# Transformer layers: four attention variants, gated mixing and product-key expert retrieval

A Trainium2 kernel in raw Bass, and a series of changes to it. Each change is traced through the code, then its result is given.

The kernel runs its phases (several attention heads, feed-forward tiles, gating, expert retrieval and expert evaluation) on one core with hand-placed semaphores. Every counted instruction raises a `Counter`, whose tickets `needs` turns into `wait_ge`. A `fori` body is traced once, and a ticket made inside it waits for `t.value + t.loop.i * t.coef`, where the per-pass increments come from an earlier build. Matmuls write eight PSUM banks, Vector and Scalar read them into SBUF, Pool handles some elementwise work and DMA issue, and `barrier` makes the four compute engines wait for all main counters. In `scatter`, Pool and Vector build one-hot factors `B` and `A`, the Tensor engine multiplies them, Scalar copies the product into `G[half]`, and Pool stores it to DRAM.

## The inputs

The reference program's inputs, by name, type and shape:

~~~text
x: float32 [1, 512, 1024]
attn_norm: float32 [2, 1024]
ffn_norm: float32 [2, 1024]
ev_w_in: float32 [1, 1024, 2840]
ev_cmp_pos_k: float32 [1, 32, 64]
ev_cmp_pos_v: float32 [1, 32, 64]
ev_cmp_w_k: float32 [1, 2048, 64]
ev_cmp_w_v: float32 [1, 2048, 64]
ev_w_out: float32 [1, 1024, 1024]
od_w_in: float32 [1, 1024, 3088]
od_b_f: float32 [1, 16]
od_w_out: float32 [1, 1024, 1024]
ffn_w_in: float32 [2, 1024, 5632]
ffn_conv_w: float32 [2, 3, 2816]
ffn_conv_b: float32 [2, 2816]
ffn_w_out: float32 [2, 2816, 1024]
final_norm: float32 [1024]
c_2: float32 [1, 1024]
ctx_2: float32 [1, 256, 1024]
c_ctx_2: float32 [1024]
ada_w_2: float32 [1, 1024, 6144]
ada_b_2: float32 [1, 6144]
norm1_g_2: float32 [1, 1024]
norm2_g_2: float32 [1, 1024]
w_in_2: float32 [1, 1024, 4608]
na_rpb_2: float32 [1, 8, 15, 31]
gm_ln_g_2: float32 [1, 512]
gm_ws_2: float32 [1, 8, 128, 128]
gm_bs_2: float32 [1, 8, 128]
w_proj_a_2: float32 [1, 512, 1024]
w_proj_b_2: float32 [1, 512, 1024]
w_out_2: float32 [1, 1024, 1024]
peer_wq_2: float32 [1, 1024, 2048]
peer_keys_2: float32 [1, 8, 2, 128, 128]
peer_u_2: float32 [1, 16384, 1024]
peer_v_2: float32 [1, 16384, 1024]
final_g_2: float32 [1024]
~~~

## The kernel

This version passes the check below. Parts that the changes do not touch are left out, as marked.

~~~python
from contextlib import ExitStack, contextmanager
import numpy as np
import concourse.bass as bass
from concourse import mybir
F32 = mybir.dt.float32
F32R = mybir.dt.float32r
BF16 = mybir.dt.bfloat16
U32 = mybir.dt.uint32
ALU = mybir.AluOpType
ACT = mybir.ActivationFunctionType
AX = mybir.AxisListType
P = 128
D = 1024
KT = D // P
T = 512
TT = T // P
DH = 64
FF = 2816
FFT = FF // P
FFH = FFT // 2
N_CMP = 31
CMP_LEN = 32
CTX = 256
CTT = CTX // P
N_ADA = 6 * KT
HK = 128
PEER_GROUPS = 16
TOK_BATCH = 32
N_BATCH = T // TOK_BATCH
SCALE = 0.125
NEG = -1e30
EPS = 1e-6
COLS = {}
# ... lines 34 to 39 left out
N_COLS = _at
TABS = {}
_at = 0
for _name, _n in (("cos", T), ("sin", T), ("cos_cmp", 32), ("sin_cmp", 32), ("perm", P), ("ident", P),
                  ("causal_neg", P), ("strict_t", P), ("tri", P), ("win_neg", DH), ("cmp_neg", TT * 32),
                  ("iota", P), ("iota16", 16)):
    TABS[_name] = _at
    _at += _n
N_TABS = _at
class Loop:
    def __init__(self, i, name, deltas):
        self.i, self.name, self.deltas = i, name, deltas
class Ticket:
    def __init__(self, sem, value, coef=0, loop=None):
        self.sem, self.value, self.coef, self.loop = sem, value, coef, loop
class Program:
    def __init__(self, nc, deltas):
        self.nc, self.deltas, self.found = nc, deltas, {}
        self.loop = None
        self.counters = []
        self.stack = ExitStack()
        self.waited = {}
        self.gates = {e.engine: self.stack.enter_context(nc.semaphore(n)) for n, e in (("dve_gate", nc.vector), ("pool_gate", nc.gpsimd))}
        self.pe, self.dve, self.act, self.pool = (Counter(self, n) for n in ("pe_done", "dve_done", "act_done", "pool_done"))
    def needs(self, engine, *tickets):
        for t in tickets:
            if t is None:
                continue
            if isinstance(t, (list, tuple)):
                self.needs(engine, *t)
                continue
            assert t.loop is None or t.loop is self.loop, "a ticket of a loop that has ended"
            if t.value <= 0 and t.coef == 0:
                continue
            key = (engine.engine, t.sem, t.loop.name if t.loop else None)
            assert t.value > 0, "a wait on a register's value has to be positive from the first pass on"
            if self.waited.get(key, 0) >= t.value:
                continue
            self.waited[key] = t.value
            engine.wait_ge(t.sem, t.value + t.loop.i * t.coef if t.loop and t.coef else t.value)
    def needs_first(self, engine, *tickets):
        self.needs(engine, *tickets)
        if self.loop:
            engine.sem_inc(self.gates[engine.engine], 1)
    @contextmanager
    def fori(self, name, n):
        start = [(c, c.n) for c in self.counters]
        deltas = self.deltas.get(name, {})
        self.waited = {}
        with self.nc.Fori(0, n) as i:
            self.loop = Loop(i, name, deltas)
            yield i
        self.found[name] = {c.name: c.n - s for c, s in start}
        self.loop = None
        self.waited = {}
        for c, s in start:
            c.n = s + n * (c.n - s)
    def delta(self, name):
        return self.loop.deltas.get(name, 0) if self.loop else 0
class Counter:
    def __init__(self, prog, name, step=1):
        self.prog, self.name, self.step, self.n = prog, name, step, 0
        self.sem = prog.stack.enter_context(prog.nc.semaphore(name))
        prog.counters.append(self)
    def did(self, ins):
        self.n += 1
        ins.then_inc(self.sem, self.step)
        return self.now()
    def now(self, back=0):
        p = self.prog
        return Ticket(self.sem, (self.n - back) * self.step, p.delta(self.name) * self.step, p.loop)
def run_together(*gens):
    live = [[g, k] for g, k in gens]
    while live:
        for entry in list(live):
            for _ in range(entry[1]):
                try:
                    next(entry[0])
                except StopIteration:
                    live.remove(entry)
                    break
def program(nc, io, deltas):
    pr = Program(nc, deltas)
    top = pr.stack
    needs, PE, DVE, AC, PO = pr.needs, pr.pe, pr.dve, pr.act, pr.pool
    te, ve, sc, gp, sy = nc.tensor, nc.vector, nc.scalar, nc.gpsimd, nc.sync
    def sb(stack, name, shape, dt=F32):
        return stack.enter_context(nc.sbuf_tensor(name, shape, dt))
    bank = [top.enter_context(nc.psum_tensor(f"bank{b}", [P, 512], F32)) for b in range(8)]
    lin = bank[0:2]
    s_bank, t_bank, o_bank, x_bank = bank[2:4], bank[4:6], bank[6], bank[7]
    WMAX = FFH * P
# ... lines 132 to 142 left out
    w_in = [top.enter_context(nc.semaphore(f"weights_in{s}")) for s in range(2)]
# ... lines 144 to 153 left out
    def load_weights():
        unit, at = 0, {"w8": 0, "w11": 0}
        def fetch(src, k, unit_base, row, after):
            slot = (unit_base + k) % 2
            if after is not None:
                sy.wait_ge(lo_done.sem, after)
            n = io[src].shape[2]
            sy.dma_start(w_raw[slot][:, 0:n], io[src][row, :, :].rearrange("a p n -> p (a n)") if not isinstance(row, int)
                         else io[src][row]).then_inc(w_in[slot], 16)
        for src, n in plan:
            done = 0
# ... lines 165 to 206 left out
    def h_unit(b, **kw):
        return unit(b, [(slice(0, T), [(k, h_hi[:, k, :], h_lo[:, k, :]) for k in range(KT)])], **kw)
    def now(gen):
        while True:
            try:
                next(gen)
            except StopIteration as e:
                return e.value
    def everything():
        return [c.now() for c in (PE, DVE, AC, PO, used, lo_done, hi_done, *lin_act, *lin_dve)]
    def all_but_pe():
        return [c.now() for c in (DVE, AC, PO, *lin_act, *lin_dve)]
    def barrier():
        t = everything()
        for e in (te, ve, sc, gp):
            needs(e, t)
    def split(hi, lo, src, *before):
        needs(sc, *before)
        a = AC.did(sc.activation(hi, src, ACT.Copy))
        needs(ve, *before)
        needs(ve, a)
        return DVE.did(ve.tensor_tensor(lo, src, hi, ALU.subtract))
    def col(name, k=0, n=1):
        return cols[:, COLS[name] + k:COLS[name] + k + n]
    def dma_in(name, dst, src, engine=None):
        c = Counter(pr, name, 16)
        return c.did((engine or sc).dma_start(dst, src))
# ... lines 234 to 238 left out
    t_ones = PO.did(gp.memset(ones[:, :], 1.0))
    def rstd_of(stack, tag, sums, n, denom, ready, mean_sq=None):
        v, y0, t1, y = (sb(stack, f"{tag}_{s}", [P, n]) for s in ("v", "y0", "t1", "y"))
        needs(ve, ready)
# ... lines 243 to 259 left out
        return y, DVE.did(ve.tensor_tensor(y[:, :], y0[:, :], t1[:, :], ALU.mult))
    def column_sums(stack, tag, src, tiles, n, out, square, ready):
        if square:
            sq = [sb(stack, f"{tag}_sq{s}", [P, n]) for s in range(2)]
# ... lines 264 to 273 left out
        return freed[(tiles - 1) % 2]
    def norm(tag, src, n, gain, shift, hi, lo, ready):
        with ExitStack() as st:
            needs(te, t_ones, everything())
# ... lines 278 to 290 left out
    def norm_plain(tag, gain):
        with ExitStack() as st:
            needs(te, everything())
            s = column_sums(st, tag, x, KT, T, bank[2][:, :], True, None)
            rstd, r = rstd_of(st, tag, bank[2][:, :], T, D, s)
            needs(ve, r)
            for k in range(KT):
                DVE.did(ve.scalar_tensor_tensor(x[:, k, :], x[:, k, :], gain(k), rstd[:, :], ALU.mult, ALU.mult))
            barrier()
# ... lines 300 to 307 left out
            def step(j, dst, bias):
                t = now(unit(j, [(slice(0, 2), [(k, c_hi[:, k, :], c_lo[:, k, :]) for k in range(KT)])], before=(r,)))
                needs(ve, t, t_cols)
                lin_dve[j].did(ve.tensor_scalar(dst, lin[j][:, 0:2], bias, None, ALU.add))
# ... lines 312 to 331 left out
    def out_proj(name, hi, lo, gain=None):
        with pr.fori(name, KT // 2) as i:
            out_units(i, hi, lo, gain)
    def to_natural(vT, v_nat, s, tiles, ready, freed, reader=None):
        needs(te, ready, freed, t_ident)
        for j in range(tiles):
            a = te.transpose(s[:, j * P:(j + 1) * P], vT[:, j * P:(j + 1) * P], ident[:, :])
        a = PE.did(a)
        needs(sc, a)
        return (reader or AC).did(sc.activation(v_nat, s[:, 0:tiles * P].rearrange("p (j d) -> p j d", j=tiles), ACT.Copy))
    def softmax_rows(S, Pm, width, small, k, scale, ready, guard=False, gate=None):
        mx, nm, rs, rc = (small[:, 4 * k + c:4 * k + c + 1] for c in range(4))
        needs(ve, ready)
# ... lines 345 to 371 left out
    def nsa_phase(st, o_hi, o_lo):
# ... lines 373 to 388 left out
        def project(dst):
            b = used.n % 2
            t = now(h_unit(b))
            needs(sc, t)
            return lin_act[b].did(sc.activation(dst, lin[b][:, :], ACT.Copy))
# ... lines 394 to 455 left out
        PT = [[sb(st, f"nsa_pt{hh}{b}", [P, TT, P]) for b in range(3)] for hh in range(2)]
        small = [sb(st, f"nsa_small{hh}", [P, 12]) for hh in range(2)]
        q_ready = [None, None]
        def project_q(s, entry):
            b = used.n % 2
            t = yield from h_unit(b)
            needs(sc, t, *entry)
            a = lin_act[b].did(sc.activation(raw[:, :], lin[b][:, :], ACT.Copy))
            yield
            q_ready[s] = rope(q[s][:, :], raw[:, :], T, cos, sin, x_bank[:, :], a, entry)
        def head(hh, s, gate, entry):
            rows = slice(hh * DH, hh * DH + DH)
            S, Tb, sm = s_bank[hh], t_bank[hh], small[hh]
            last_pv = entry
            for i in range(TT):
                kw = (i + 1) * P
                ready = []
                s_read = last_pv
                for b, (key, w) in enumerate(((kc, N_CMP), (keys[0], kw), (keys[1], kw))):
                    needs(te, q_ready[s], s_read, t_kc)
                    a = PE.did(te.matmul(S[:, 0:w], q[s][rows, i * P:(i + 1) * P], key[rows, 0:w], start=True, stop=True))
                    yield
                    needs(ve, a, t_cneg, t_neg, last_pv)
                    part = S[:, 0:w] if b == 0 else S[:, i * P:(i + 1) * P]
                    a = DVE.did(ve.tensor_tensor(part, part, cneg[:, i, 0:w] if b == 0 else neg[:, :], ALU.add))
                    needs(sc, last_pv)
                    yield
                    p_ready, s_read = softmax_rows(S[:, 0:w], Pm[hh][b][:, 0:w], w, sm, b, SCALE, a, b == 0, gates[:, i, gate(hh, b)])
                    ready.append(p_ready)
                    yield
                t_read = last_pv
                for b, w in enumerate((N_CMP, kw, kw)):
                    needs(te, ready[b], t_read)
                    for j in range(0, w, P):
                        n = min(P, w - j)
                        a = te.transpose(Tb[0:n, j:j + P], Pm[hh][b][:, j:j + n], ident[:, :])
                    a = PE.did(a)
                    needs(sc, a, last_pv)
                    n = min(P, w)
                    t_read = AC.did(sc.activation(PT[hh][b][0:n, 0:(w + P - 1) // P, :],
                                                  Tb[0:n, 0:max(w, P)].rearrange("p (j q) -> p j q", q=P), ACT.Copy))
                    yield
                needs(te, t_read, t_vc, *entry)
                out = o_bank[rows, i * P:(i + 1) * P]
                te.matmul(out, vc[0:N_CMP, rows], PT[hh][0][0:N_CMP, 0, :], start=True, stop=False)
                for b in range(2):
                    for j in range(i + 1):
                        a = te.matmul(out, vals[b][:, j, rows], PT[hh][b + 1][:, j, :], start=False, stop=(b == 1 and j == i))
                last_pv = [PE.did(a)]
                yield
        def pair_out(pair):
            return split(o_hi[:, pair, :], o_lo[:, pair, :], o_bank[:, :], PE.now())
        with pr.fori("nsa", 2) as i:
# ... lines 509 to 511 left out
            def gate(s):
                return lambda hh, b: bass.ds((i * 2 + s) * 3 + (12 * hh + b), 1)
            run_together((head(0, 0, gate(0), entry), 1), (head(1, 0, gate(0), entry), 1), (project_q(1, entry), 1))
            t = pair_out(bass.ds(i * 2 + 4, 1))
            run_together((head(0, 1, gate(1), [t]), 1), (head(1, 1, gate(1), [t]), 1))
            pair_out(bass.ds(i * 2 + 5, 1))
    def project_pair(bufs, s, entry):
        q, k, v, vT = bufs
        for dst in (q[s], k[s], vT):
            b = used.n % 2
            t = yield from h_unit(b)
            needs(sc, t, *entry)
            a = lin_act[b].did(sc.activation(dst[:, :], lin[b][:, :], ACT.Copy))
            yield
        return to_natural(vT, v[s][:, :, :], lin[b], TT, a, a, lin_act[b])
    def stick_phase(st, o_hi, o_lo):
# ... lines 528 to 532 left out
        tri = sb(st, "tri", [P, P])
        t_strict = dma_in("strict_in", strict[:, :], tabs("strict_t", P))
        t_tri = dma_in("tri_in", tri[:, :], tabs("tri", P))
        work = [[sb(st, f"sb_{nm}{hh}", [P, T]) for nm in ("t", "ls", "lk", "a")] for hh in range(2)]
        later = [sb(st, f"sb_later{hh}", [P, T]) for hh in range(2)]
        ready = [None, None]
        def project(s, entry):
            ready[s] = yield from project_pair((q, k, v, vT), s, entry)
        def head(hh, s, entry):
            rows = slice(hh * DH, hh * DH + DH)
            tt, ls, lk, aw = work[hh]
            Z, A = s_bank[hh], t_bank[hh]
            prev = entry
            for n, j in enumerate(reversed(range(TT))):
                lo = j * P
                w = slice(lo, T)
                needs(te, ready[s], *prev)
                a = PE.did(te.matmul(Z[:, w], k[s][rows, lo:lo + P], q[s][rows, w], start=True, stop=True))
                yield
                needs(sc, a, *prev)
                z_abs = b = AC.did(sc.activation(tt[:, w], Z[:, w], ACT.Abs, scale=SCALE))
                needs(sc, b)
                b = AC.did(sc.activation(tt[:, w], tt[:, w], ACT.Exp, scale=-1.0))
                yield
                needs(sc, b)
                b = AC.did(sc.activation(tt[:, w], tt[:, w], ACT.Ln, bias=1.0))
                needs(ve, z_abs, *prev)
                c = DVE.did(ve.tensor_scalar(ls[:, w], Z[:, w], SCALE, 0.0, ALU.mult, ALU.min))
                yield
                needs(ve, b, c)
                c = DVE.did(ve.tensor_tensor(ls[:, w], ls[:, w], tt[:, w], ALU.subtract))
                needs(ve, c)
                c = DVE.did(ve.scalar_tensor_tensor(lk[:, w], Z[:, w], -SCALE, ls[:, w], ALU.mult, ALU.add))
                yield
                needs(gp, c, t_strict)
                m = PO.did(gp.tensor_tensor(lk[:, lo:lo + P], lk[:, lo:lo + P], strict[:, :], ALU.mult))
                needs(te, m, t_tri)
                a = te.matmul(A[:, w], tri[:, :], lk[:, w], start=True, stop=(n == 0))
                if n:
                    a = te.matmul(A[:, lo + P:T], ones[:, :], later[hh][:, lo + P:T], start=False, stop=True)
                a = PE.did(a)
                pr.needs_first(gp, m, a)
                if n:
                    PO.did(gp.tensor_copy(later[hh][:, lo:lo + P], lk[:, lo:lo + P]))
                    m2 = PO.did(gp.tensor_tensor(later[hh][:, lo + P:T], later[hh][:, lo + P:T], lk[:, lo + P:T], ALU.add))
                else:
                    m2 = PO.did(gp.tensor_copy(later[hh][:, w], lk[:, w]))
                yield
                needs(ve, a)
                c = DVE.did(ve.tensor_tensor(ls[:, w], A[:, w], ls[:, w], ALU.add))
                needs(sc, c)
                b = AC.did(sc.activation(aw[:, w], ls[:, w], ACT.Exp))
                yield
                needs(gp, b)
                m3 = PO.did(gp.tensor_tensor(aw[:, lo:lo + P], aw[:, lo:lo + P], strict[:, :], ALU.mult))
                needs(te, b, m3)
                a = te.matmul(o_bank[rows, lo:lo + P], v[s][:, j, rows], aw[:, lo:lo + P], start=(n == 0), stop=False)
                if n:
                    a = te.matmul(o_bank[rows, lo + P:T], v[s][:, j, rows], aw[:, lo + P:T], start=False, stop=(j == 0))
                a = PE.did(a)
                prev = [a, m2, m3]
                yield
        def pair_out(pair):
            return split(o_hi[:, pair, :], o_lo[:, pair, :], o_bank[:, :], PE.now())
        with pr.fori("stick", 2) as i:
            entry = everything()
            now(project(0, entry))
            run_together((head(0, 0, entry), 1), (head(1, 0, entry), 1), (project(1, entry), 1))
            t = pair_out(bass.ds(i * 2, 1))
            run_together((head(0, 1, [t]), 1), (head(1, 1, [t]), 1))
            pair_out(bass.ds(i * 2 + 1, 1))
    def ffn_phase(layer):
        with ExitStack() as st:
# ... lines 606 to 612 left out
            def hidden_tile(f, dst, then=KT):
                base = COLS["conv_w"] + layer * 3 * FFT
                tap = lambda n: cols[:, bass.ds(f + (base + n * FFT), 1)]
                bias = cols[:, bass.ds(f + (COLS["conv_b"] + layer * FFT), 1)]
                before = [DVE.now(), AC.now()]
                t = now(h_unit(0))
# ... lines 619 to 650 left out
    def fox_phase(st, o_hi, o_lo):
# ... lines 652 to 661 left out
        PT = [[sb(st, f"fx_pt{hh}{b}", [P, TT, P]) for b in range(2)] for hh in range(2)]
# ... lines 663 to 685 left out
        def project(s, entry):
            ready[s] = yield from project_pair((q, k, v, vT), s, entry)
        def head(hh, s, pick, entry):
            rows = slice(hh * DH, hh * DH + DH)
            needs(ve, t_cum, t_ident, *entry)
            c = DVE.did(ve.tensor_scalar(row[rows, :], cum[rows, :], pick(hh), None, ALU.mult))
            Tb, sm = t_bank[hh], small[hh]
            S = s_bank[hh]
            s_free, pt_free, t_free = list(entry), [None, None], list(entry)
            for i in range(TT):
                kw = (i + 1) * P
                Pb, PTb = Pm[hh][i % 2], PT[hh][i % 2]
                needs(te, ready[s], c, *s_free)
                te.matmul(S[:, 0:kw], q[s][rows, i * P:(i + 1) * P], k[s][rows, 0:kw], start=True, stop=False)
                a = PE.did(te.matmul(S[:, 0:kw], ones[rows, :], row[rows, 0:kw], start=False, stop=True))
                yield
                needs(ve, a, t_neg)
                diag = S[:, i * P:(i + 1) * P]
                a = DVE.did(ve.tensor_tensor(diag, diag, neg[:, :], ALU.add))
                needs(sc, pt_free[i % 2], *entry)
                yield
                pd, s_read = softmax_rows(S[:, 0:kw], Pb[:, 0:kw], kw, sm, i % 2, SCALE, a)
                s_free = [s_read]
                yield
                needs(te, pd, *t_free)
                for j in range(i + 1):
                    a = te.transpose(Tb[:, j * P:(j + 1) * P], Pb[:, j * P:(j + 1) * P], ident[:, :])
                a = PE.did(a)
                needs(sc, a, pt_free[i % 2], *entry)
                b = AC.did(sc.activation(PTb[:, 0:i + 1, :], Tb[:, 0:kw].rearrange("p (j q) -> p j q", q=P), ACT.Copy))
                t_free = [b]
                yield
                needs(te, b, *entry)
                for j in range(i + 1):
                    a = te.matmul(o_bank[rows, i * P:(i + 1) * P], v[s][:, j, rows], PTb[:, j, :], start=(j == 0), stop=(j == i))
                pt_free[i % 2] = PE.did(a)
                yield
        def pair_out(pair):
            return split(o_hi[:, pair, :], o_lo[:, pair, :], o_bank[:, :], PE.now())
        def pick(pair):
            return lambda hh: ident[hh * DH:hh * DH + DH, bass.ds(pair * 2 + (hh + hh * DH), 1)]
# ... lines 727 to 741 left out
    NK = T + CTX
    NKT = NK // P
    def neighbour_phase(st, y_hi, y_lo):
# ... lines 745 to 759 left out
        PT = [sb(st, f"na_pt{hh}", [P, NKT, P]) for hh in range(2)]
# ... lines 761 to 765 left out
        def project(s, pair, entry):
            needs(sc, *entry)
            t = bias_in[s].did(sc.dma_start(bias[s][:, :, :], io["bias"][pair].rearrange("a p (d c) -> p (a d) c", c=DH)))
            for n, dst in enumerate((q[s], k[s], vT)):
                b = used.n % 2
                xb = x_bank[:, (n - 1) * CTX:n * CTX] if n else None
                more = [(xb, [(kk, hc_hi[:, kk, :], hc_lo[:, kk, :]) for kk in range(KT)])] if n else []
                a = yield from unit(b, [main] + more, before=[*entry, xb_read[0]])
                needs(sc, a)
                a = lin_act[b].did(sc.activation(dst[:, 0:T], lin[b][:, :], ACT.Copy))
                if n:
                    xb_read[0] = a = AC.did(sc.activation(dst[:, T:NK], xb, ACT.Copy))
                yield
            a1 = to_natural(vT, v[s][:, 0:TT, :], lin[b], TT, [a, lin_act[b].now()], None, lin_act[b])
            xb_read[0] = a2 = to_natural(vT[:, T:NK], v[s][:, TT:NKT, :], x_bank, CTT, a, None)
            yield
            needs(ve, t, t_win)
            b_ready[s] = DVE.did(ve.tensor_tensor(bias[s][:, :, :], bias[s][:, :, :],
                                                  win[:, :].unsqueeze(1).to_broadcast([P, 28, DH]), ALU.add))
            ready[s] = [a1, a2]
        def head(hh, s, entry):
            rows = slice(hh * DH, hh * DH + DH)
            S, Tb = s_bank[hh], t_bank[hh]
            last = list(entry)
            for i in range(TT):
                needs(te, ready[s], *last)
                lhs = q[s][rows, i * P:(i + 1) * P]
                te.matmul(S[:, :], lhs, k[s][rows, 0:T], start=True, stop=True)
                a = PE.did(te.matmul(Tb[:, 0:CTX], lhs, k[s][rows, T:NK], start=True, stop=True))
                yield
                needs(ve, a, b_ready[s], *last)
                e0 = 14 * hh + 6 - 2 * i
                c = DVE.did(ve.scalar_tensor_tensor(sc_sb[hh][:, 0:T], S[:, :], SCALE,
                                                    bias[s][:, e0:e0 + 8, :].rearrange("p d c -> p (d c)"), ALU.mult, ALU.add))
                needs(sc, a, *last)
                b = AC.did(sc.activation(sc_sb[hh][:, T:NK], Tb[:, 0:CTX], ACT.Copy, scale=SCALE))
                yield
                pd, _ = softmax_rows(sc_sb[hh][:, :], Pm[hh][:, :], NK, small[hh], 0, 1.0, [b, c])
                yield
                needs(te, pd, c, b)
                for j in range(TT):
                    te.transpose(Tb[:, j * P:(j + 1) * P], Pm[hh][:, j * P:(j + 1) * P], ident[:, :])
                for j in range(CTT):
                    a = te.transpose(S[:, j * P:(j + 1) * P], Pm[hh][:, T + j * P:T + (j + 1) * P], ident[:, :])
                a = PE.did(a)
                needs(sc, a, *last)
                AC.did(sc.activation(PT[hh][:, 0:TT, :], Tb[:, :].rearrange("p (j q) -> p j q", q=P), ACT.Copy))
                b = AC.did(sc.activation(PT[hh][:, TT:NKT, :], S[:, 0:CTX].rearrange("p (j q) -> p j q", q=P), ACT.Copy))
                yield
                needs(te, b)
                for j in range(NKT):
                    a = te.matmul(o_bank[rows, i * P:(i + 1) * P], v[s][:, j, rows], PT[hh][:, j, :], start=(j == 0), stop=(j == NKT - 1))
                last = [PE.did(a)]
                yield
        def pair_out(pair):
            return split(y_hi[:, pair, :], y_lo[:, pair, :], o_bank[:, :], PE.now())
        with pr.fori("neighbour", 2) as i:
            entry = everything()
            ready[:], b_ready[:], xb_read[:] = [None, None], [None, None], [None]
            now(project(0, bass.ds(i * 2, 1), entry))
            run_together((head(0, 0, entry), 1), (head(1, 0, entry), 1), (project(1, bass.ds(i * 2 + 1, 1), [*entry, *everything()]), 1))
            t = pair_out(bass.ds(i * 2, 1))
            run_together((head(0, 1, [t]), 1), (head(1, 1, [t]), 1))
            pair_out(bass.ds(i * 2 + 1, 1))
        barrier()
    CT = 4
    def gating_phase(st, y_hi, y_lo):
        gv = sb(st, "gv", [P, CT, T])
        u = sb(st, "gu", [P, CT, T])
        vn = sb(st, "vn", [P, TT, CT * P])
        wsT = sb(st, "wsT", [P, 8, P])
        bs = sb(st, "bs", [P, CT, P])
        t_ws = dma_in("ws_in", wsT[:, :, :], io["ws"])
        t_bs = dma_in("bs_in", bs[:, :, :], io["bs"])
        for name, dst in (("gv", gv), ("gu", u)):
            with pr.fori(name, CT // 2) as i:
                for j in range(2):
                    t = now(h_unit(j))
                    needs(sc, t)
                    lin_act[j].did(sc.activation(dst[:, bass.ds(i * 2 + j, 1), :], lin[j][:, :], ACT.Gelu_apprx_tanh))
        barrier()
        with ExitStack() as s2:
            mean = sb(s2, "ln_mean", [P, T])
            s = column_sums(s2, "ln1", gv, CT, T, bank[2][:, :], False, None)
            needs(ve, s)
            a = DVE.did(ve.tensor_scalar(mean[:, :], bank[2][:, :], 1.0 / (CT * P), None, ALU.mult))
# ... lines 852 to 869 left out
            for k in range(CT):
                b = s_bank[k % 2]
                needs(te, t_vn, t_ws, r, done[k % 2])
                for g2 in range(2):
                    for n in range(TT):
                        c = te.matmul(b[g2 * DH:(g2 + 1) * DH, n * P:(n + 1) * P], vn[:, n, k * P + g2 * DH:k * P + (g2 + 1) * DH],
                                      wsT[:, 2 * k + g2, :], start=True, stop=True)
                c = PE.did(c)
# ... lines 878 to 884 left out
    def merge_phase(st, a_hi, a_lo, b_hi, b_lo, m_hi, m_lo):
# ... lines 886 to 888 left out
        with pr.fori("merge", KT // 2) as i:
            free = [DVE.now(), AC.now()]
            for j in range(2):
# ... lines 892 to 899 left out
                needs(ve, t, s, lin_act[0].now(), lin_act[1].now())
                c = lin_dve[b].did(ve.tensor_tensor(ga[:, :], lin[b][:, :], ga[:, :], ALU.mult))
                d = DVE.did(ve.tensor_tensor(gb[:, :], x_bank[:, :], gb[:, :], ALU.mult))
                needs(ve, c, d, *free)
                d = DVE.did(ve.tensor_tensor(m[:, :], ga[:, :], gb[:, :], ALU.add))
                dst = bass.ds(i * 2 + j, 1)
                free = [split(m_hi[:, dst, :], m_lo[:, dst, :], m[:, :], d)]
        barrier()
    mod_flat = mod[:, :, :].rearrange("p a c -> p (a c)")
    H8 = 8
    K16 = 16
    G_TOK = 16
    G_BATCH = T // G_TOK
    g_dram = nc.dram_tensor("expert_weights", (G_BATCH, P, HK, G_TOK), F32).ap()
    def top16(vals, index, src, work, ready):
        first = pr.needs_first
        first(ve, ready)
        a = DVE.did(ve.max(vals[0], src))
        first(ve, a)
        DVE.did(ve.max_index(index[0], vals[0], src))
        a = DVE.did(ve.match_replace(work, vals[0], src, -3e38))
        first(ve, a)
        a = DVE.did(ve.max(vals[1], work))
        first(ve, a)
        return DVE.did(ve.max_index(index[1], vals[1], work))
    def peer_phase():
        with ExitStack() as st:
            gT = sb(st, "gT", [P, T])
            iT = sb(st, "iT", [P, T])
            jT = sb(st, "jT", [P, T])
            with ExitStack() as s2:
                retrieve(s2, gT, iT, jT)
                barrier()
            with ExitStack() as s2:
                scatter(s2, gT, iT, jT)
                barrier()
        with ExitStack() as st:
            experts(st)
            barrier()
    def retrieve(st, gT, iT, jT):
        keysT = sb(st, "keysT", [P, 16, P])
        t_keys = dma_in("keys_in", keysT[:, :, :], io["keys"])
        iota16 = sb(st, "iota16", [P, K16])
        t_iota = dma_in("iota16_in", iota16[:, :], tabs("iota16", K16))
        qT = [sb(st, f"pq{j}", [P, T]) for j in range(2)]
        s_sb = [sb(st, f"ps{j}", [P, TT, P]) for j in range(2)]
# ... lines 946 to 950 left out
        with pr.fori("keys", 8) as i:
            before = [DVE.now(), PE.now(), AC.now()]
            for j in range(2):
# ... lines 954 to 957 left out
                for n in range(TT):
                    a = te.matmul(t_bank[j][:, n * P:(n + 1) * P], qT[j][:, n * P:(n + 1) * P],
                                  keysT[:, bass.ds(i * 2 + j, 1), :], start=True, stop=True)
                a = PE.did(a)
                needs(sc, a)
# ... lines 963 to 966 left out
            needs(ve, a)
            DVE.did(ve.tensor_copy(vals[:, :, bass.ds(i * 2, 2), :], two_v[:, :, :, :]))
            DVE.did(ve.tensor_copy(index[:, :, bass.ds(i * 2, 2), :], two_i[:, :, :, :]))
        barrier()
        cand = sb(st, "cand", [P, H8, K16, K16])
# ... lines 972 to 979 left out
        with pr.fori("combine", TT) as i:
            needs(ve, everything(), t_iota)
            mine = bass.ds(i, 1)
            v4 = vals[:, mine, :, :].rearrange("p a (h c) k -> p (a h) c k", c=2)
            first = v4[:, :, 0, :].unsqueeze(3).to_broadcast([P, H8, K16, K16])
            second = v4[:, :, 1, :].unsqueeze(2).to_broadcast([P, H8, K16, K16])
            a = DVE.did(ve.tensor_tensor(cand[:, :, :, :], first, second, ALU.add))
            DVE.did(ve.tensor_copy(idxf[:, :, :, :].rearrange("p h c k -> p (h c) k"), index[:, mine, :, :].rearrange("p a c k -> p (a c) k")))
            for h in range(H8):
# ... lines 989 to 1000 left out
            c = DVE.did(ve.tensor_tensor(g3, g3, rs[:, :].unsqueeze(2).to_broadcast([P, H8, K16]), ALU.mult))
            for half in range(2):
                if half == 0:
                    c = DVE.did(ve.tensor_scalar(part[:, :, :], pos[:, :, :], 4, None, ALU.logical_shift_right))
                else:
# ... lines 1006 to 1010 left out
                c = DVE.did(ve.tensor_tensor(o3, partf[:, :, :].rearrange("p h k -> p (h k)").unsqueeze(2).to_broadcast([P, HK, K16]),
                                             iota16[:, :].unsqueeze(1).to_broadcast([P, HK, K16]), ALU.is_equal))
                needs(ve, c)
                c = DVE.did(ve.tensor_tensor(oh[:, :, :, :], oh[:, :, :, :],
                                             idxf[:, :, half, :].unsqueeze(2).to_broadcast([P, H8, K16, K16]), ALU.mult))
                needs(ve, c)
                c = DVE.did(ve.tensor_reduce(res[:, 1 + half, :], o3, AX.X, ALU.add))
                needs(ve, c)
            needs(te, c)
            for n in range(3):
                a = te.transpose(t_bank[0][:, n * P:(n + 1) * P], res[:, n, :], ident[:, :])
            a = PE.did(a)
            needs(sc, a)
            for n, dst in enumerate((gT, iT, jT)):
                AC.did(sc.activation(dst[:, bass.ds(i * P, P)], t_bank[0][:, n * P:(n + 1) * P], ACT.Copy))
    def scatter(st, gT, iT, jT):
        iota = sb(st, "iota", [P, P])
        A = [sb(st, f"oneA{b}", [P, 4, P]) for b in range(4)]
        B = [sb(st, f"oneB{b}", [P, 4, P]) for b in range(4)]
        j_now = sb(st, "j_now", [P, 2 * G_TOK])
        G = [sb(st, f"G{b}", [P, HK, G_TOK]) for b in range(2)]
        banks = s_bank + t_bank
        out = [Counter(pr, f"G_dma{b}", 16) for b in range(2)]
        t_iota = [out[b].did(gp.dma_start(iota[:, b * DH:(b + 1) * DH], tabs("iota", P)[:, b * DH:(b + 1) * DH])) for b in range(2)]
        needs(ve, t_iota)
        needs(gp, t_iota)
        with pr.fori("scatter", G_BATCH // 2) as i:
            pe_t = [PE.now(3 - b) for b in range(4)]
            act_t = [AC.now(3 - b) for b in range(4)]
            pr.needs_first(gp, PO.now())
            b = PO.did(gp.tensor_copy(j_now[:, :], jT[:, bass.ds(i * 2 * G_TOK, 2 * G_TOK)]))
            pr.needs_first(gp, b)
            for half in range(2):
                needs(sc, out[half].now())
                for grp in range(4):
                    pr.needs_first(gp, pe_t[grp])
                    for n in range(4):
                        k = half * G_TOK + grp * 4 + n
                        b = PO.did(gp.tensor_scalar(B[grp][:, n, :], iota[:, :], j_now[:, k:k + 1], None, ALU.is_equal))
                    needs(ve, pe_t[grp])
                    for n in range(4):
                        tok = bass.ds(i * 2 * G_TOK + (half * G_TOK + grp * 4 + n), 1)
                        a = DVE.did(ve.tensor_scalar(A[grp][:, n, :], iota[:, :], iT[:, tok], gT[:, tok], ALU.is_equal, ALU.mult))
                    needs(te, a, b, act_t[grp])
                    for n in range(4):
                        c = te.matmul(banks[grp][:, n * P:(n + 1) * P], B[grp][:, n, :], A[grp][:, n, :], start=True, stop=True)
                    pe_t[grp] = PE.did(c)
                    needs(sc, pe_t[grp])
                    act_t[grp] = AC.did(sc.activation(G[half][:, :, grp * 4:grp * 4 + 4],
                                                      banks[grp][:, :].rearrange("p (t i) -> p i t", t=4), ACT.Copy))
                needs(gp, act_t[3])
                out[half].did(gp.dma_start(g_dram[bass.ds(i * 2 + half, 1), :, :, :].rearrange("a p i t -> (a p) i t"), G[half][:, :, :]))
        state["g_written"] = [c.now() for c in out]
    def experts(st):
        Gin = sb(st, "Gin", [P, G_BATCH, H8, G_TOK])
        af = [sb(st, f"af{j}", [P, T]) for j in range(2)]
        e_hi = sb(st, "e_hi", [P, KT, T], F32R)
        e_lo = sb(st, "e_lo", [P, KT, T], F32R)
        g_in = Counter(pr, "G_in", 16)
        needs(gp, state["g_written"])
        def group(i, last):
            before = everything()
            needs(gp, before)
            t_g = g_in.did(gp.dma_start(Gin[:, :, :, :].rearrange("p b i t -> p b (i t)"),
                                        g_dram[:, :, bass.ds(i * H8, H8), :].rearrange("b p i t -> p b (i t)")))
            for j in range(KT):
                b = j % 2
# ... lines 1078 to 1080 left out
                needs(ve, a, t_g, before)
                c = DVE.did(ve.tensor_tensor(af[b][:, :].rearrange("p (b t) -> p b t", t=G_TOK),
                                             af[b][:, :].rearrange("p (b t) -> p b t", t=G_TOK), Gin[:, :, j, :], ALU.mult))
                if j == 0:
                    fr = [None, None]
# ... lines 1086 to 1092 left out
        with pr.fori("experts", PEER_GROUPS - 1) as i:
            group(i, False)
        group(PEER_GROUPS - 1, True)
    state = {}
    def gain_of(name, off=0):
        return lambda k: col(name, off + k)
# ... lines 1099 to 1131 left out
def units_of(w, blocks=KT):
    k, n = w.shape
    return w.reshape(blocks, P, n // P, P).transpose(2, 1, 0, 3).reshape(n // P, P, blocks * P)
def padded(w, n=P):
    out = np.zeros((w.shape[0], n), w.dtype)
    out[:, :w.shape[1]] = w
    return out
def by_tile(v):
    return v.reshape(-1, P).T
def tables():
    t = np.zeros((P, N_TABS), np.float32)
    def put(name, a):
        t[:a.shape[0], TABS[name]:TABS[name] + a.shape[1]] = a
# ... lines 1145 to 1176 left out
def layout(a):
# ... lines 1178 to 1192 left out
    for layer in range(2):
        if layer == 1:
            od = a["od_w_in"][0]
            f = od[:, 3072:3088]
            u8.append(units_of(np.concatenate([padded(f, DH), padded(f, DH)], 1)))
            u8 += [units_of(pair(od[:, 1024 * n:1024 * (n + 1)], p)) for p in range(8) for n in range(3)]
            u8.append(units_of(a["od_w_out"][0]))
# ... lines 1200 to 1206 left out
    pab = np.concatenate([a["w_proj_a_2"][0], a["w_proj_b_2"][0]])
    three = np.stack([units_of(w[:, 2560:3584]), units_of(w[:, 3584:4608]), units_of(pab)], 1)
    u8.append(three.reshape(24, P, D))
    u8.append(units_of(a["w_out_2"][0]))
    u8.append(units_of(a["peer_wq_2"][0]))
    U = a["peer_u_2"][0].reshape(PEER_GROUPS, 8, P, KT, P).transpose(0, 1, 4, 3, 2).reshape(PEER_GROUPS, 8, P, D)
    V = a["peer_v_2"][0].reshape(PEER_GROUPS, 8, P, KT, P).transpose(0, 3, 2, 1, 4).reshape(PEER_GROUPS, 8, P, D)
    u8.append(np.concatenate([U, V], 1).reshape(PEER_GROUPS * 16, P, D))
    out = {"w8": np.concatenate(u8), "w11": np.concatenate(u11), "tabs": tables()}
    to_tiles = lambda m: m.T.reshape(KT, P, -1).transpose(1, 0, 2)
    out["x"] = to_tiles(a["x"][0])
    out["ctx"] = to_tiles(a["ctx_2"][0])
    cols = np.zeros((P, N_COLS), np.float32)
    def put(name, m):
        cols[:, COLS[name]:COLS[name] + m.shape[1]] = m
# ... lines 1222 to 1225 left out
    bf = np.zeros((P, 1), np.float32)
    bf[0:16, 0] = bf[DH:DH + 16, 0] = a["od_b_f"][0]
    put("b_f", bf)
    put("c", np.stack([by_tile(a["c_2"].reshape(-1)), by_tile(a["c_ctx_2"])], 2).reshape(P, 16))
    for name, key in (("pe_k", "ev_cmp_pos_k"), ("pe_v", "ev_cmp_pos_v")):
        put(name, np.concatenate([a[key][0].T, a[key][0].T]))
    out["cols"] = cols
    cw = np.zeros((2, P, CMP_LEN, P), np.float32)
    for n, key in enumerate(("ev_cmp_w_k", "ev_cmp_w_v")):
        w = a[key][0].reshape(CMP_LEN, DH, DH).transpose(1, 0, 2)
        cw[n, 0:DH, :, 0:DH] = w
        cw[n, DH:, :, DH:] = w
    out["cmp_w"] = cw
    rpb = a["na_rpb_2"][0]
    c = np.arange(DH)
    dc = np.clip(c[None, :] - c[:, None] + 15, 0, 30)
    e = np.arange(1, 15)
    b = np.stack([rpb[:, (e - r)[:, None, None], dc[None]] for r in range(2)], 1)
    out["bias"] = b.transpose(0, 1, 3, 2, 4).reshape(4, 2, P, 14, DH).transpose(0, 2, 1, 3, 4).reshape(4, P, 28 * DH)
    out["ws"] = a["gm_ws_2"][0].transpose(2, 0, 1)
    out["bs"] = np.repeat(a["gm_bs_2"][0].reshape(4, 2, 1, P), DH, axis=2).reshape(4, P, P).transpose(1, 0, 2)
    out["keys"] = a["peer_keys_2"][0].reshape(16, P, P).transpose(2, 0, 1)
    return {k: np.ascontiguousarray(v) for k, v in out.items()}
def build(arrays, deltas):
    import concourse.bacc as bacc
    nc = bacc.Bacc("TRN2", target_bir_lowering=False, num_devices=1)
    io = {n: nc.dram_tensor(f"in_{n}", v, F32, kind="ExternalInput").ap() for n, v in arrays.items()}
    io["out"] = nc.dram_tensor("out_y", (P, KT, T), F32, kind="ExternalOutput").ap()
    return nc, program(nc, io, deltas)
def kernel(**inputs):
    from concourse.bass_utils import run_bass_kernel_spmd
    arrays = layout({k: np.asarray(v) for k, v in inputs.items()})
    shapes = {k: v.shape for k, v in arrays.items()}
    _, deltas = build(shapes, {})
    nc, _ = build(shapes, deltas)
    r = run_bass_kernel_spmd(nc, [{f"in_{k}": v for k, v in arrays.items()}], core_ids=[0])
    y = r.results[0]["out_y"]
    return np.ascontiguousarray(y.transpose(2, 1, 0).reshape(1, T, D))
~~~

## The check

Each version is built for the chip and then run in the instruction-level simulator with its race detector on. The run must end, and the outputs must be finite and agree with the reference within bounds. A version can fail by a data race (a PSUM bank conflict among them), a semaphore race, a deadlock, NaN or inf, wrong values, a read of memory that it has not written, or a refusal by the build. The simulator fills memory that was never written with NaN and refuses most reads of bytes that still belong to an earlier tile.

## Change 1, to the kernel above

~~~diff
--- before.py
+++ after.py
@@ -1043,14 +1043,12 @@
             for half in range(2):
                 needs(sc, out[half].now())
                 for grp in range(4):
-                    pr.needs_first(gp, pe_t[grp])
-                    for n in range(4):
-                        k = half * G_TOK + grp * 4 + n
-                        b = PO.did(gp.tensor_scalar(B[grp][:, n, :], iota[:, :], j_now[:, k:k + 1], None, ALU.is_equal))
-                    needs(ve, pe_t[grp])
                     for n in range(4):
                         tok = bass.ds(i * 2 * G_TOK + (half * G_TOK + grp * 4 + n), 1)
+                        needs(ve, pe_t[grp])
                         a = DVE.did(ve.tensor_scalar(A[grp][:, n, :], iota[:, :], iT[:, tok], gT[:, tok], ALU.is_equal, ALU.mult))
+                        needs(gp, pe_t[grp])
+                        b = PO.did(gp.tensor_scalar(B[grp][:, n, :], iota[:, :], jT[:, tok], None, ALU.is_equal))
                     needs(te, a, b, act_t[grp])
                     for n in range(4):
                         c = te.matmul(banks[grp][:, n * P:(n + 1) * P], B[grp][:, n, :], A[grp][:, n, :], start=True, stop=True)
~~~

The change makes `scatter` build `B[grp]` from `jT[:, tok]` instead of `j_now`, alternates the Vector and Pool writes, and issues Pool's wait through `needs`. Two things are to be checked: whether `jT[:, tok]` gives Pool the column that `j_now[:, k:k+1]` held, and whether `needs(gp, pe_t[grp])` keeps every write of `B[grp]` behind the matmuls that last read it.

`j_now` is copied from the 32 columns of `jT` that begin at `i * 2 * G_TOK`, and `k` is `half * G_TOK + grp * 4 + n`. `tok` starts at `i * 2 * G_TOK` plus that same sum, for example offset 23 for `half` 1, `grp` 1, `n` 3. Scalar writes `jT` in `combine`, and `barrier()` between `retrieve` and `scatter` makes Pool wait for `AC.now()`. Pool therefore reads the same, finished column.

The Tensor engine counts eight groups per pass, and the last four belong to half 1, groups 0 to 3. With N counted at entry, `pe_t` gives Pool the thresholds N-3 to N in half 0 and N+1 to N+4 in half 1, each plus 8`i`. They rise, so `n` 0 emits a wait for every group; for `n` 1 to 3 the ticket is skipped, with that wait already ahead in Pool's stream. Each write of `B[grp]` thus follows the matmuls that last read it, and `needs(te, a, b, act_t[grp])` takes the fourth tickets.

Verdict: it passes the check.

Result: the version passed the check.

## Change 2, on top of change 1

~~~diff
--- before.py
+++ after.py
@@ -59,7 +59,6 @@
         self.counters = []
         self.stack = ExitStack()
         self.waited = {}
-        self.gates = {e.engine: self.stack.enter_context(nc.semaphore(n)) for n, e in (("dve_gate", nc.vector), ("pool_gate", nc.gpsimd))}
         self.pe, self.dve, self.act, self.pool = (Counter(self, n) for n in ("pe_done", "dve_done", "act_done", "pool_done"))
     def needs(self, engine, *tickets):
         for t in tickets:
@@ -72,15 +71,10 @@
             if t.value <= 0 and t.coef == 0:
                 continue
             key = (engine.engine, t.sem, t.loop.name if t.loop else None)
-            assert t.value > 0, "a wait on a register's value has to be positive from the first pass on"
             if self.waited.get(key, 0) >= t.value:
                 continue
             self.waited[key] = t.value
             engine.wait_ge(t.sem, t.value + t.loop.i * t.coef if t.loop and t.coef else t.value)
-    def needs_first(self, engine, *tickets):
-        self.needs(engine, *tickets)
-        if self.loop:
-            engine.sem_inc(self.gates[engine.engine], 1)
     @contextmanager
     def fori(self, name, n):
         start = [(c, c.n) for c in self.counters]
@@ -571,7 +565,7 @@
                 if n:
                     a = te.matmul(A[:, lo + P:T], ones[:, :], later[hh][:, lo + P:T], start=False, stop=True)
                 a = PE.did(a)
-                pr.needs_first(gp, m, a)
+                needs(gp, m, a)
                 if n:
                     PO.did(gp.tensor_copy(later[hh][:, lo:lo + P], lk[:, lo:lo + P]))
                     m2 = PO.did(gp.tensor_tensor(later[hh][:, lo + P:T], later[hh][:, lo + P:T], lk[:, lo + P:T], ALU.add))
@@ -912,15 +906,14 @@
     G_BATCH = T // G_TOK
     g_dram = nc.dram_tensor("expert_weights", (G_BATCH, P, HK, G_TOK), F32).ap()
     def top16(vals, index, src, work, ready):
-        first = pr.needs_first
-        first(ve, ready)
+        needs(ve, ready)
         a = DVE.did(ve.max(vals[0], src))
-        first(ve, a)
+        needs(ve, a)
         DVE.did(ve.max_index(index[0], vals[0], src))
         a = DVE.did(ve.match_replace(work, vals[0], src, -3e38))
-        first(ve, a)
+        needs(ve, a)
         a = DVE.did(ve.max(vals[1], work))
-        first(ve, a)
+        needs(ve, a)
         return DVE.did(ve.max_index(index[1], vals[1], work))
     def peer_phase():
         with ExitStack() as st:
@@ -1025,21 +1018,17 @@
                 AC.did(sc.activation(dst[:, bass.ds(i * P, P)], t_bank[0][:, n * P:(n + 1) * P], ACT.Copy))
     def scatter(st, gT, iT, jT):
         iota = sb(st, "iota", [P, P])
+        t_iota = dma_in("iota_in", iota[:, :], tabs("iota", P))
         A = [sb(st, f"oneA{b}", [P, 4, P]) for b in range(4)]
         B = [sb(st, f"oneB{b}", [P, 4, P]) for b in range(4)]
-        j_now = sb(st, "j_now", [P, 2 * G_TOK])
         G = [sb(st, f"G{b}", [P, HK, G_TOK]) for b in range(2)]
         banks = s_bank + t_bank
-        out = [Counter(pr, f"G_dma{b}", 16) for b in range(2)]
-        t_iota = [out[b].did(gp.dma_start(iota[:, b * DH:(b + 1) * DH], tabs("iota", P)[:, b * DH:(b + 1) * DH])) for b in range(2)]
+        out = [Counter(pr, f"G_out{b}", 16) for b in range(2)]
         needs(ve, t_iota)
         needs(gp, t_iota)
         with pr.fori("scatter", G_BATCH // 2) as i:
             pe_t = [PE.now(3 - b) for b in range(4)]
             act_t = [AC.now(3 - b) for b in range(4)]
-            pr.needs_first(gp, PO.now())
-            b = PO.did(gp.tensor_copy(j_now[:, :], jT[:, bass.ds(i * 2 * G_TOK, 2 * G_TOK)]))
-            pr.needs_first(gp, b)
             for half in range(2):
                 needs(sc, out[half].now())
                 for grp in range(4):
~~~

The change removes the gates, `needs_first`, the assertion and `j_now`, loads `iota` through `dma_in`, and gives `out` fresh `G_out` counters used only for stores. Two things are to be checked: whether `t_iota` covers all of `iota` before Vector and Pool read it, and whether `needs(sc, out[half].now())` holds each pass's writes of `G[half]` until the previous pass's store has read it.

`dma_in("iota_in", ...)` issues one DMA over all 128 columns and returns a ticket of value 16 with `coef` 0, since no loop is open. `needs(ve, t_iota)` and `needs(gp, t_iota)` wait for all 16 before the loop, so `iota` is complete for both readers.

The `G_out` counters have `n` 0 when `needs(sc, out[half].now())` is traced, ahead of the store. In the second build each advances once per pass, so the ticket has `t.value` 0 and `coef` 16. The test `t.value <= 0 and t.coef == 0` lets it through, but `self.waited.get(key, 0) >= t.value` compares 0 with 0 and takes `continue`. No wait is emitted in any pass.

Pass 0 issues the store of `G[0]`. In pass 1 Scalar writes `G[0]` after only `pe_t[grp]`. That chain runs through Pool's stream past the point where the store was issued, but the Trainium skill's DMA page makes the full semaphore increment the sign of completion. Scalar can overwrite `G[0]` while the store still reads it.

Verdict: it fails with a data race.

Result: the version failed with a data race.

~~~text
RaceCondition: Single-core race (core 0)
WRITE(G0) without proper synchronization with prior op READ(G0) that updates G_out0 to 16, but this WRITE only waited on G_out0 >= 0. The prior op is SDMA packets on SWDGE queue 0 (qPoolDynamic) engines 0,1,2,3,4,5,6,7,8,9,10,11,12,13,14,15 (#0 on engine 0).
Prior Instruction I-15182 :  PL DMACopy out=[dt.float32@expert_weights_set:R[Pool_tmp_15180][[2048, 128], [1, 2048]], R64[Pool_bcreg1_lo:Pool_bcreg1_hi]] in=[dt.float32@G0_set:[[2048, 128], [1, 2048]], R64[Pool_bcreg1_lo:Pool_bcreg1_hi]] queue=qPoolDynamic mode=Copy oob_is_err=True cce_op=AluOpType.bypass single_packet=False ant_dge_precooked=False  update:S[G_out0]+=16
[cut]
~~~

## Change 3, on top of change 1

~~~diff
--- before.py
+++ after.py
@@ -59,7 +59,6 @@
         self.counters = []
         self.stack = ExitStack()
         self.waited = {}
-        self.gates = {e.engine: self.stack.enter_context(nc.semaphore(n)) for n, e in (("dve_gate", nc.vector), ("pool_gate", nc.gpsimd))}
         self.pe, self.dve, self.act, self.pool = (Counter(self, n) for n in ("pe_done", "dve_done", "act_done", "pool_done"))
     def needs(self, engine, *tickets):
         for t in tickets:
@@ -72,15 +71,10 @@
             if t.value <= 0 and t.coef == 0:
                 continue
             key = (engine.engine, t.sem, t.loop.name if t.loop else None)
-            assert t.value > 0, "a wait on a register's value has to be positive from the first pass on"
             if self.waited.get(key, 0) >= t.value:
                 continue
             self.waited[key] = t.value
             engine.wait_ge(t.sem, t.value + t.loop.i * t.coef if t.loop and t.coef else t.value)
-    def needs_first(self, engine, *tickets):
-        self.needs(engine, *tickets)
-        if self.loop:
-            engine.sem_inc(self.gates[engine.engine], 1)
     @contextmanager
     def fori(self, name, n):
         start = [(c, c.n) for c in self.counters]
@@ -571,7 +565,7 @@
                 if n:
                     a = te.matmul(A[:, lo + P:T], ones[:, :], later[hh][:, lo + P:T], start=False, stop=True)
                 a = PE.did(a)
-                pr.needs_first(gp, m, a)
+                needs(gp, m, a)
                 if n:
                     PO.did(gp.tensor_copy(later[hh][:, lo:lo + P], lk[:, lo:lo + P]))
                     m2 = PO.did(gp.tensor_tensor(later[hh][:, lo + P:T], later[hh][:, lo + P:T], lk[:, lo + P:T], ALU.add))
@@ -912,15 +906,14 @@
     G_BATCH = T // G_TOK
     g_dram = nc.dram_tensor("expert_weights", (G_BATCH, P, HK, G_TOK), F32).ap()
     def top16(vals, index, src, work, ready):
-        first = pr.needs_first
-        first(ve, ready)
+        needs(ve, ready)
         a = DVE.did(ve.max(vals[0], src))
-        first(ve, a)
+        needs(ve, a)
         DVE.did(ve.max_index(index[0], vals[0], src))
         a = DVE.did(ve.match_replace(work, vals[0], src, -3e38))
-        first(ve, a)
+        needs(ve, a)
         a = DVE.did(ve.max(vals[1], work))
-        first(ve, a)
+        needs(ve, a)
         return DVE.did(ve.max_index(index[1], vals[1], work))
     def peer_phase():
         with ExitStack() as st:
@@ -1027,7 +1020,6 @@
         iota = sb(st, "iota", [P, P])
         A = [sb(st, f"oneA{b}", [P, 4, P]) for b in range(4)]
         B = [sb(st, f"oneB{b}", [P, 4, P]) for b in range(4)]
-        j_now = sb(st, "j_now", [P, 2 * G_TOK])
         G = [sb(st, f"G{b}", [P, HK, G_TOK]) for b in range(2)]
         banks = s_bank + t_bank
         out = [Counter(pr, f"G_dma{b}", 16) for b in range(2)]
@@ -1037,9 +1029,6 @@
         with pr.fori("scatter", G_BATCH // 2) as i:
             pe_t = [PE.now(3 - b) for b in range(4)]
             act_t = [AC.now(3 - b) for b in range(4)]
-            pr.needs_first(gp, PO.now())
-            b = PO.did(gp.tensor_copy(j_now[:, :], jT[:, bass.ds(i * 2 * G_TOK, 2 * G_TOK)]))
-            pr.needs_first(gp, b)
             for half in range(2):
                 needs(sc, out[half].now())
                 for grp in range(4):
~~~

The change removes the gates, `needs_first`, the assertion and the `j_now` buffer with its copy, leaving plain `needs` in `top16` and the `stick` head. Two things are to be checked: whether every ticket with a nonzero `coef` reaches `needs` with a positive `t.value`, and whether the waits in `top16` and before the `later` updates still order each instruction after the results it reads.

The removed assertion stood in the version it starts from, which completes both builds with it. The diff leaves the `did` calls of `PE`, `DVE`, `AC` and the `G_dma` counters untouched, so their tickets keep their values, and `out[half].now()` still starts at 16 from the `iota` loads. Only Pool's count changes, from 33 to 32 per `scatter` pass. `t_ones` counts one before any loop, so no Pool ticket drops to 0. `b` for the matmuls is still assigned by the writes of `B[grp]`.

`needs_first` called `self.needs` on the same tickets and then raised a gate, so plain `needs` emits the same waits. With D counted when `top16` starts its work, `max` is D+1, `max_index` D+2, `match_replace` D+3 and the second `max` D+4. Waits for D+1, D+3 and D+4 precede the readers of `vals[0]`, `work` and `vals[1]`. In the `stick` head, `needs(gp, m, a)` still waits for the product in `lk` and for the matmul that reads `later[hh]`.

Verdict: it passes the check.

Result: the version passed the check.

## Change 4, on top of change 3

~~~diff
--- before.py
+++ after.py
@@ -59,6 +59,7 @@
         self.counters = []
         self.stack = ExitStack()
         self.waited = {}
+        self.gates = {e.engine: self.stack.enter_context(nc.semaphore(n)) for n, e in (("dve_gate", nc.vector), ("pool_gate", nc.gpsimd))}
         self.pe, self.dve, self.act, self.pool = (Counter(self, n) for n in ("pe_done", "dve_done", "act_done", "pool_done"))
     def needs(self, engine, *tickets):
         for t in tickets:
@@ -71,10 +72,15 @@
             if t.value <= 0 and t.coef == 0:
                 continue
             key = (engine.engine, t.sem, t.loop.name if t.loop else None)
+            assert t.value > 0, "a wait on a register's value has to be positive from the first pass on"
             if self.waited.get(key, 0) >= t.value:
                 continue
             self.waited[key] = t.value
             engine.wait_ge(t.sem, t.value + t.loop.i * t.coef if t.loop and t.coef else t.value)
+    def needs_first(self, engine, *tickets):
+        self.needs(engine, *tickets)
+        if self.loop:
+            engine.sem_inc(self.gates[engine.engine], 1)
     @contextmanager
     def fori(self, name, n):
         start = [(c, c.n) for c in self.counters]
@@ -1020,6 +1026,7 @@
         iota = sb(st, "iota", [P, P])
         A = [sb(st, f"oneA{b}", [P, 4, P]) for b in range(4)]
         B = [sb(st, f"oneB{b}", [P, 4, P]) for b in range(4)]
+        j_now = sb(st, "j_now", [P, 2 * G_TOK])
         G = [sb(st, f"G{b}", [P, HK, G_TOK]) for b in range(2)]
         banks = s_bank + t_bank
         out = [Counter(pr, f"G_dma{b}", 16) for b in range(2)]
@@ -1029,6 +1036,9 @@
         with pr.fori("scatter", G_BATCH // 2) as i:
             pe_t = [PE.now(3 - b) for b in range(4)]
             act_t = [AC.now(3 - b) for b in range(4)]
+            pr.needs_first(gp, PO.now())
+            b = PO.did(gp.tensor_copy(j_now[:, :], jT[:, bass.ds(i * 2 * G_TOK, 2 * G_TOK)]))
+            pr.needs_first(gp, b)
             for half in range(2):
                 needs(sc, out[half].now())
                 for grp in range(4):
~~~

The change restores the gates, `needs_first`, the assertion and the copy into `j_now`, while `B[grp]` is still built from `jT[:, tok]`. Two things are to be checked: whether each pass's copy into `j_now` is ordered after the preceding Pool work by `PO.now()`, and whether every ticket with a nonzero `coef` that reaches `needs` satisfies the restored assertion in both builds.

`pr.needs_first(gp, PO.now())` opens each pass, ahead of the copy. A pass counts 33 Pool instructions, one copy and 32 writes of `B`, so with Q counted at entry the wait in pass `i` is Q + 33`i`, all the Pool work counted before that pass. Q is at least 1 from `t_ones`, and `waited` is empty on entry, so the wait is emitted. `j_now` is thus rewritten only after the previous copy has finished, and `barrier()` has settled its source `jT`. `B[grp]` takes `jT[:, tok]`.

In the first build every `coef` is 0, and a zero value leaves at the earlier test. In the second, `out[half].now()` in `scatter` has 16. The printed lines of `combine` alone add 4 to `PE` and 12 to `AC`, so `PE.now(3 - b)` and `AC.now(3 - b)` are at least 1 and 9. Elsewhere the tickets and counts equal those of the kernel printed above, which carries the same assertion. The gates' `sem_inc` belongs to no `Counter` and shifts no ticket.

Verdict: it passes the check.

Result: the version passed the check.
